# A change to a kernel

A Trainium2 kernel in Tile. Each change is traced through the code before it is run; then its result is given, and at the end why.

## The inputs

From the reference program:

~~~python
D_MODEL = 1024
BATCH = 1
SEQ = 1024
DEPTH = 2
DEC_BATCH = 8
DEC_SEQ = 4
PAST_LEN = 1024
PAGE_SIZE = 128
N_BRANCH = 4
BRANCH_W = D_MODEL // 2
POOL_WINDOWS = (2, 4, 8, 16)
POOL_GROUPS = len(POOL_WINDOWS)
POOL_GC = BRANCH_W // POOL_GROUPS
POOL_BUF = max(POOL_WINDOWS) - 1
SCONV_K = 3
CCONV_K = 31
HEAD_DK = 64
HEAD_DV = 2 * HEAD_DK
N_HEADS = BRANCH_W // HEAD_DV
ATTN_SCALE = HEAD_DK ** -0.5
ROPE_THETA = 10000.0
Q_BLOCK = 128
EPS = 1e-6
IN_SIZES = (BRANCH_W, 3 * BRANCH_W, 2 * BRANCH_W, N_HEADS * 2 * HEAD_DK, N_HEADS * 2 * HEAD_DK, N_HEADS * HEAD_DV, N_BRANCH * BRANCH_W, N_BRANCH * D_MODEL)
N_IN = sum(IN_SIZES)
kernel_name = 'hybrid_pool_conv_diffattn_step'
_drawn_inputs = setup_inputs
def setup_inputs(seed: int = 0) -> dict:
    key = jax.random.key(seed)
    ks = iter(jax.random.split(key, 32))
    def nrm(shape, sc):
        return jax.random.normal(next(ks), shape, jnp.float32) * sc
    n_pages = PAST_LEN // PAGE_SIZE
    n_used = DEC_BATCH * n_pages
    n_pool = n_used + n_used // 4
    page_table = jax.random.permutation(next(ks), n_pool)[:n_used].reshape(DEC_BATCH, n_pages).astype(jnp.int32)
    return {
        'x_prompt': nrm((BATCH, SEQ, D_MODEL), 1.0),
        'x_sample': nrm((DEC_BATCH, DEC_SEQ, D_MODEL), 1.0),
        'cache_k': nrm((DEPTH, n_pool, PAGE_SIZE, N_HEADS, 2, HEAD_DK), 1.0),
        'cache_v': nrm((DEPTH, n_pool, PAGE_SIZE, N_HEADS, HEAD_DV), 1.0),
        'page_table': page_table,
        'state_pool': nrm((DEPTH, DEC_BATCH, POOL_BUF, BRANCH_W), 1.0),
        'state_sconv': nrm((DEPTH, DEC_BATCH, SCONV_K - 1, BRANCH_W), 1.0),
        'state_cconv': nrm((DEPTH, DEC_BATCH, CCONV_K - 1, BRANCH_W), 0.5),
        'c_prompt': nrm((BATCH, D_MODEL), 1.0),
        'c_sample': nrm((DEC_BATCH, D_MODEL), 1.0),
        'w_ada': nrm((DEPTH, D_MODEL, 3 * D_MODEL), 0.5 * D_MODEL ** -0.5),
        'b_ada': nrm((DEPTH, 3 * D_MODEL), 0.01),
        'g_pre': 1.0 + nrm((DEPTH, D_MODEL), 0.05),
        'g_post': 1.0 + nrm((DEPTH, D_MODEL), 0.05),
        'w_in': nrm((DEPTH, D_MODEL, N_IN), D_MODEL ** -0.5),
        'w_pool': nrm((DEPTH, POOL_GROUPS, POOL_GC, POOL_GC), POOL_GC ** -0.5),
        'pool_scale': 1.0 + nrm((DEPTH, BRANCH_W), 0.1),
        'w_sconv': nrm((DEPTH, SCONV_K, BRANCH_W), SCONV_K ** -0.5),
        'w_cconv': nrm((DEPTH, CCONV_K, BRANCH_W), CCONV_K ** -0.5),
        'b_cconv': nrm((DEPTH, BRANCH_W), 0.01),
        'g_cnorm': 1.0 + nrm((DEPTH, BRANCH_W), 0.05),
        'b_cnorm': nrm((DEPTH, BRANCH_W), 0.01),
        'lambda_qk': nrm((DEPTH, 4, HEAD_DK), 0.1),
        'g_subln': 1.0 + nrm((DEPTH, HEAD_DV), 0.05),
        'w_branch': nrm((DEPTH, N_BRANCH, BRANCH_W, D_MODEL), BRANCH_W ** -0.5),
        'w_o': nrm((DEPTH, D_MODEL, D_MODEL), D_MODEL ** -0.5),
    }
def setup_inputs(seed=0):
    import zlib
    import numpy as np
    out = dict(_drawn_inputs(seed))
    spreads = {}
    factors = {'g_post': 2.696,
     'b_cconv': 8.0,
     'g_cnorm': 6.752,
     'b_cnorm': 59.437,
     'lambda_qk': 7.467,
     'g_subln': 6.191,
     'pool_scale': 4.757}
    for name, (base, spread) in spreads.items():
        noise = np.random.default_rng([zlib.crc32(name.encode()), seed]).standard_normal(out[name].shape)
        drawn = base * np.exp(spread * noise) if base else spread * noise
        out[name] = __import__('jax').numpy.asarray(drawn.astype(out[name].dtype))
    for name, factor in factors.items():
        out[name] = (out[name] * factor).astype(out[name].dtype)
    return out
~~~

## The kernel

This version passes the check below. Parts that the changes do not touch are left out, as marked.

~~~python
import math
from collections import deque
from contextlib import ExitStack
import concourse.bass as bass
import concourse.tile as tile
from concourse import mybir
from concourse._compat import with_exitstack
F32 = mybir.dt.float32
F32R = mybir.dt.float32r
BF16 = mybir.dt.bfloat16
I32 = mybir.dt.int32
AF = mybir.ActivationFunctionType
ALU = mybir.AluOpType
AX = mybir.AxisListType
P = 128
D = 1024
SEQ = 1024
DEPTH = 2
NB = 8
NT = 4
NS = NB * NT
T = SEQ + NS
TB = T // 3
NPR = SEQ - 2 * TB
KC = D // P
HD = 64
NH = 4
PAST = 1024
PAGE = 128
NPG = PAST // PAGE
NPOOL = NB * NPG + NB * NPG // 4
EPS = 1e-6
NEG = -1e30
NREG = 48
NORM_POOL = (2, 4)
NWA = 8
LATE = (1, 1)
HALVES = range(4), range(4, 8)
DI = (4, 2)
DY = ((14, 4), (6, 4))
GST = True
NOSYNC = mybir.DependencyInfo(mybir.DependencyClass.NoSync, mybir.DependencyReason.SCHED_ONLY)
O_A, O_B, O_C, O_HB = 0, 512, 1024, 1536
O_VAL, O_GL = 2048, 2560
O_Q, O_K, O_V = 3072, 3584, 4096
O_MG, O_MRG = 4608, 6656
BR_A, BR_B, BR_C, BR_D = 0, 1, 2, 3
MERGE_ORDER = (BR_A, BR_B, BR_D, BR_C)
def layer_units():
    at = lambda o, i: ("in", o + i * P)
# ... lines 51 to 65 left out
UNITS = layer_units()
NU = len(UNITS)
assert len(set(UNITS)) == NU == 108
VEC = {}
_o = 0
for _n, _w in (("b_ada", 24), ("g_pre", 8), ("g_post", 8), ("pool_scale", 4), ("w_sconv", 12),
               ("w_cconv", 124), ("b_cconv", 4), ("g_cnorm", 4), ("b_cnorm", 4), ("g_subln", 1)):
    VEC[_n] = (_o, _w)
    _o += _w
NVEC = _o
CST = {}
_o = 0
for _n, _w in (("ident", 128), ("maskdec", 32), ("sel", 64), ("ptab", 60), ("map", 2), ("mask", 128)):
    CST[_n] = (_o, _w)
    _o += _w
NCST = _o
@with_exitstack
def step_kernel(ctx, tc, xT, wst, wada, kc, vc, ptab, stp, sts, stc, cT, vecs, wpool, lamqk, cst, rope,
                y_o, k_o, v_o, pp_o, sp_o, cp_o, ps_o, ss_o, cs_o):
    nc = tc.nc
    ve, sc, gp, te, sp = nc.vector, nc.scalar, nc.gpsimd, nc.tensor, nc.sync
    dq = sc
    class Pool:
        def __init__(self, name, side=None, bufs=1, **kw):
            self.g = tc.tile_pool(name=name, bufs=bufs, side=side, **kw)
            self.p = self.g.__enter__()
        def __call__(self, tag, *dims, rows=P, bufs=None, dt=F32):
            return self.p.tile([rows, *dims], dt, tag=tag, name=f"{tag}_t", bufs=bufs)
        def close(self):
            self.g.__exit__(None, None, None)
    LEFT, RIGHT = "left", "right"
    def R(ap):
        return ap.bitcast(F32R)
    const = Pool("const", LEFT)
    cs = const("cs", CST["mask"][0])
    identr, maskr = const("identr", P), const("maskr", P)
    vec = const("vec", DEPTH, NVEC)
    ones = const("ones", P)
    epsc = const("epsc", 1)
    scs = const("scs", KC, 32)
    modT = [const(f"modT{l}", 24, 9) for l in range(DEPTH)]
    Am = const("Am", KC, 9)
    GG = const("GG", KC, 9)
    lamt = const("lamt", 4)
    nlam = [const(f"nlam{l}", 1) for l in range(DEPTH)]
    lamrow = [const(f"lamrow{l}", 1) for l in range(DEPTH)]
    hv = const("hv", DEPTH, 14)
    pt = const.p.tile([1, NB * NPG], I32, tag="pt", name="pt_t")
    sml = const("sml", 4, 8)
    decs = const("decs", 8)
    wp = Pool("wp", LEFT)
    dram = Pool("dram", space=bass.MemoryType.DRAM)
    xmid = dram("xmid", P, KC, TB, rows=3)
    ysp = dram("ysp", 4, P, T, rows=2 * DEPTH)
    csp = dram("csp", 4, P, T, rows=DEPTH)
    psA = Pool("psA", bufs=2, space=bass.MemoryType.PSUM)
    psm = {"M": None, "i": 0}
    def mm():
        i = psm["i"]
        psm["i"] += 1
        if psm["M"] is not None and i % 5 >= 2:
            return psm["M"]("m2", 512, bufs=3)[:, 0:TB]
        return psA("mm", 512)[:, 0:TB]
    def ms(n=512):
        return psA("ms", 512)[:, 0:n]
    def cv(name, l, i=0, n=1):
        o, _ = VEC[name]
        return vec[:, l, o + i:o + i + n]
    def cc(name, rows=P):
        o, w = CST[name]
        return cs[:rows, o:o + w]
    ident = cc("ident")
    class Ring:
        def __init__(self, pool, nst, nhl):
            self.pool, self.nst, self.nhl = pool, nst, nhl
            self.q, self.fin, self.st, self.hl = [], [], {}, {}
            self.own, self.dest, self.queue = [], {}, sp
            self.nd = self.ns = 0
        def add(self, src):
            self.q.append(src)
            self.fin.append(False)
            return len(self.q) - 1
        def load(self, t):
            self.queue.dma_start(out=t, in_=self.q[self.nd])
            self.st[self.nd] = t
            self.nd += 1
        def pump(self, upto, eng=None, load=True):
            while True:
                while load and self.nd < min(len(self.q), self.ns + self.nst):
# ... lines 155 to 175 left out
        def get(self, i):
            assert i in self.hl, (i, self.ns, self.nd)
            return self.hl[i]
        def done(self, i, eng=None, ahead=2):
            self.fin[i] = True
            del self.hl[i]
            self.pump(i + ahead, eng)
    NST, NHL = 2, 3
    rmain = Ring(wp, NST, NHL)
    last_mm = [None]
    def pace(inst, on=None):
        on = on or last_mm[0]
        if on is not None:
            tc.add_manual_dep(inst.ins, on.ins.name, NOSYNC, reason="pacing")
    def gemm(out, pairs, first=True, last=True, hook=None, on=None):
        n = len(pairs)
        for i, (lh, rh) in enumerate(pairs):
            last_mm[0] = m = te.matmul(out=out, lhsT=R(lh), rhs=R(rh), start=first and i == 0, stop=last and i == n - 1)
            if on and i == 0:
                pace(m, on)
            if hook and i % 8 == 7 and i < n - 1:
                hook()
    def three(wh, wl, xh, xl, ks, c0, n):
        c = slice(c0, c0 + n)
        return [(w[:, k], x[:, k, c]) for w, x in ((wh, xh), (wl, xh), (wh, xl)) for k in ks]
    side, fill, later, nxt = deque(), deque(), deque(), deque()
    def step_side(n=1):
        for _ in range(n):
            while side:
                try:
                    next(side[0])
                    break
                except StopIteration:
                    side.popleft()
    def skip(n):
        for _ in range(n):
            yield
    def drain_side():
        while side:
            step_side()
    def step_fill(n):
        for _ in range(n):
            if fill:
                fill.popleft()[1]()
    def drain_fill(tag=None):
        while fill and (tag is None or any(t == tag for t, _ in fill)):
            fill.popleft()[1]()
    def after_item():
        while later:
            later.popleft()()
        while nxt:
            later.append(nxt.popleft())
    def flush():
        after_item()
        after_item()
    def ada_prep(ct):
        gp.memset(scs, 0.0)
        c = scs[:, :, 0:9]
        sc.activation(out=c, in_=ct, func=AF.Tanh, scale=0.5)
        ve.scalar_tensor_tensor(out=c, in0=c, scalar=1.0, in1=ct, op0=ALU.add, op1=ALU.mult)
        ve.tensor_scalar(out=c, in0=c, scalar1=0.5, scalar2=None, op0=ALU.mult)
    def ada_mm(acc, k, w):
        c = 32 * (k % 4)
        te.matmul(out=acc[c:c + 32], lhsT=scs[:, k], rhs=w, start=k < 4, stop=k >= 4)
    def ada_unit(ring, idx, kh, acc):
        parts = ring.get(idx)
        for k in range(4):
            ada_mm(acc, 4 * kh + k, parts[k // 2][:, (k % 2) * 512:(k % 2) * 512 + 512])
        ring.done(idx, ahead=3)
    def ada_close(l, n, acc, m18):
        pb = ms().rearrange("p (a b) -> p a b", b=P)
        sc.activation(out=m18, in_=acc, func=AF.Copy)
        for j in range(4):
            tr = te.transpose(out=pb[:, j], in_=m18[:, j * P:(j + 1) * P], identity=ident)
        m = modT[l][:, 4 * n:4 * n + 4]
        b = cv("b_ada", l, 4 * n, 4).unsqueeze(2).to_broadcast([P, 4, 9])
        ve.tensor_reduce(out=m, in_=pb.rearrange("p a (c r) -> p a r c", r=32)[:, :, 0:9], axis=AX.X, op=ALU.add)
        ve.tensor_tensor(out=m, in0=m, in1=b, op=ALU.add)
        return tr
    def make_A(l, k=0, n=KC):
        g = cv("g_pre", l, k, n).unsqueeze(2).to_broadcast([P, n, 9])
        ve.scalar_tensor_tensor(out=Am[:, k:k + n], in0=modT[l][:, 8 + k:8 + k + n], scalar=1.0, in1=g, op0=ALU.add, op1=ALU.mult)
    def make_G(l):
        g = cv("g_post", l, 0, 8).unsqueeze(2).to_broadcast([P, 8, 9])
        ve.tensor_tensor(out=GG, in0=modT[l][:, 16:24], in1=g, op=ALU.mult)
    def samp(m):
        return m[:, :, 1:9].unsqueeze(2).to_broadcast([P, KC, NT, NB])
    def scols(ap):
        return ap.rearrange("p k (t b) -> p k t b", b=NB)
    def npr(b):
        return TB if b < 2 else NPR
    def two(t):
        return [t[:, 0], t[:, 1]]
    def rstd_of(x, n, scale, dg, pb=None):
        w = max(w_ for w_ in (P, TB // 4, 64) if n % w_ == 0)
        m = n // w
        pc = ms(m)[:w]
        for j in range(m):
            te.matmul(out=pc[:, j:j + 1], lhsT=x[:, j * w:(j + 1) * w], rhs=ones[:, 0:1], start=True, stop=True)
        r = const("rsm", 8, bufs=2)[:w, 0:m]
        sc.activation(out=r, in_=pc, func=AF.Sqrt, bias=epsc[:w], scale=scale)
        ve.reciprocal(out=r, in_=r)
        rs = [r] if len(dg) == 1 else [const(f"rsm{i}", 8)[:w, 0:m] for i in range(2)]
        if len(dg) == 2:
            ve.tensor_copy(out=R(rs[0]), in_=r)
            ve.tensor_tensor(out=R(rs[1]), in0=r, in1=rs[0], op=ALU.subtract)
        cast = R if len(dg) == 2 else lambda ap: ap
        for r, d in zip(rs, dg):
            d = d[:w].rearrange("p (j t) -> p j t", t=w)
            ve.tensor_tensor(out=cast(d), in0=ident[:w, :w].unsqueeze(1).to_broadcast([w, m, w]),
                             in1=r.unsqueeze(2).to_broadcast([w, m, w]), op=ALU.mult)
        pb = ms(n) if pb is None else pb
        for i, d in enumerate(dg):
            te.matmul(out=pb, lhsT=cast(ones[:w]), rhs=cast(d[:w]), start=i == 0, stop=i == len(dg) - 1)
        return pb
    def sumsq(x, t, acc):
        for i in range(2):
            k = slice(4 * i, 4 * i + 4)
            o = t[:, k] if t.shape[1] == KC else t
            sc.activation(out=o, in_=x[:, k], func=AF.Square)
            ve.tensor_reduce(out=acc[:, i], in_=o.rearrange("p k n -> p n k"), axis=AX.X, op=ALU.add)
        ve.tensor_tensor(out=acc[:, 0], in0=acc[:, 0], in1=acc[:, 1], op=ALU.add)
        return acc[:, 0]
    def norm_apply(l, b, x, t, rs, hh, hl, pool=(), ks=range(KC)):
        n = npr(b)
        if b == 2:
            ts = t[:, :, n:]
            ve.tensor_tensor(out=ts, in0=x[:, :, n:], in1=rs[:, n:].unsqueeze(1).to_broadcast([P, KC, NS]), op=ALU.mult)
            gp.tensor_tensor(out=scols(ts), in0=scols(ts), in1=samp(Am), op=ALU.mult)
            gp.tensor_tensor(out=scols(ts), in0=scols(ts), in1=samp(modT[l][:, 0:8]), op=ALU.add)
            sc.activation(out=R(hh[:, :, n:]), in_=ts, func=AF.Copy)
            gp.tensor_tensor(out=R(hl[:, :, n:]), in0=ts, in1=hh[:, :, n:], op=ALU.subtract)
        for k in ks:
            shift = modT[l][:, k, 0:1]
            tk, hk = t[:, k, :n], hh[:, k, :n]
            if k in pool:
                gp.tensor_tensor(out=tk, in0=x[:, k, :n], in1=rs[:, :n], op=ALU.mult)
                gp.tensor_scalar(out=tk, in0=tk, scalar1=Am[:, k, 0:1], scalar2=shift, op0=ALU.mult, op1=ALU.add)
                sc.activation(out=R(hk), in_=tk, func=AF.Copy)
                gp.tensor_tensor(out=R(hl[:, k, :n]), in0=tk, in1=hk, op=ALU.subtract)
            else:
                ve.scalar_tensor_tensor(out=tk, in0=x[:, k, :n], scalar=Am[:, k, 0:1], in1=rs[:, :n], op0=ALU.mult, op1=ALU.mult)
                sc.activation(out=R(hk), in_=tk, func=AF.Identity, bias=shift)
                ve.scalar_tensor_tensor(out=R(hl[:, k, :n]), in0=tk, scalar=shift, in1=hk, op0=ALU.add, op1=ALU.subtract)
    def h_tiles():
        return [hpool(f"hh{b}", KC, TB) for b in range(3)], [hpool(f"hl{b}", KC, TB) for b in range(3)]
    pages = {}
    def page(i):
        if i in pages:
            return pages[i]
        r = sp.value_load(pt[0:1, i:i + 1], min_val=0, max_val=NPOOL - 1)
        if len(pages) < NREG:
            pages[i] = r
        return r
    def setup(mk):
        sp.dma_start(out=mk, in_=cst[:, CST["mask"][0]:])
        sp.dma_start(out=vec, in_=vecs)
        sp.dma_start(out=pt, in_=ptab)
        gp.memset(ones, 1.0)
        gp.memset(epsc, EPS)
        ve.tensor_copy(out=R(identr), in_=ident)
        ve.tensor_copy(out=R(maskr), in_=mk)
    def setup_lambda(l, lq):
        lam_init = 0.8 - 0.6 * math.exp(-0.3 * l)
        sp.dma_start(out=lq, in_=lamqk[l].unsqueeze(0).to_broadcast([P, 4, HD]))
        ve.tensor_tensor(out=lq[:, 0:2], in0=lq[:, 0::2], in1=lq[:, 1::2], op=ALU.mult)
        ve.tensor_reduce(out=lamt[:, 0:2], in_=lq[:, 0:2], axis=AX.X, op=ALU.add)
        sc.activation(out=lamt[:, 2:4], in_=lamt[:, 0:2], func=AF.Exp)
        ve.tensor_tensor(out=lamt[:, 0:1], in0=lamt[:, 3:4], in1=lamt[:, 2:3], op=ALU.subtract)
        ve.tensor_scalar(out=nlam[l], in0=lamt[:, 0:1], scalar1=-lam_init, scalar2=None, op0=ALU.add)
        ve.tensor_scalar(out=lamrow[l], in0=cc("map")[:, 1:2], scalar1=nlam[l], scalar2=cc("map")[:, 0:1], op0=ALU.mult,
                         op1=ALU.add)
        for o, name, f, w in ((0, "pool_scale", 0.5, 4), (4, "g_cnorm", 0.5, 4), (8, "b_cnorm", 0.5, 4),
                              (12, "g_subln", 0.5 * (1.0 - lam_init), 1)):
            ve.tensor_scalar(out=hv[:, l, o:o + w], in0=cv(name, l, 0, w), scalar1=f, scalar2=None, op0=ALU.mult)
    ada_q, ada_tail = deque(), deque()
    def layer(l, pos, hh, hl, begun, psB):
        vdone, gdone, kqdone = [False] * NH, [False] * NH, [0] * NH
        def weights(i, n=P):
            return [w.rearrange("p (k n) -> p k n", n=n) for w in rmain.get(i)]
        def drive(units, sides=1, fills=(0,), order=None, begun={}):
            items = order or [(u, b) for u in range(len(units)) for b in range(3)]
            for n, (u, b) in enumerate(items):
                key, ev = units[u]
                i = pos[key]
                wh, wl = weights(i)
                pb, ks = (begun[u, b], HALVES[1]) if (u, b) in begun else (mm(), range(KC))
                gemm(pb, three(wh, wl, hh[b], hl[b], ks, 0, TB), first=(u, b) not in begun, hook=step_side if sides else None)
                ev(b, pb)
                after_item()
# ... lines 366 to 369 left out
                if sides:
                    step_side()
                step_fill(fills[n % len(fills)])
        qp_ = Pool(f"qp{l}", LEFT, reuse_waits="tile")
        ep = Pool(f"ep{l}", RIGHT, reuse_waits="tile")
        knew, qsv = ep("knew", NH, NS), ep("qsv", NH, NS)
        vnew, gds = ep("vnew", NH, P, rows=NS), ep("gds", NH, NS)
        wn, fin, qf = ep("wn", P), ep("fin", 64), ep("qf", 64)
        for t, n in (("rop", 4 * TB), ("tbb", T), ("vcm", T)):
            qp_(t, n)
# ... lines 380 to 386 left out
        def ev_rope(h, is_k):
            st = {}
            def ev(b, pb):
                if b == 0:
                    t = qp_("rop", 4 * TB) if is_k or h else qp_("tbb", T)
                    st["t"] = t.rearrange("p (a b) -> p a b", b=TB)
                sw, rr = st["t"][:, 2 + b % (2 if is_k or h else 1)], st["t"][:, b % 2]
# ... lines 394 to 431 left out
            def ev(b, pb):
                if b == 0:
                    st["t"] = qp_("vcm", T)
                vcm = st["t"]
                c = slice(b * TB, (b + 1) * TB)
                sc.activation(out=vcm[:, c], in_=pb, func=AF.Copy)
                gp.dma_start(out=v_o[l, h, :, c], in_=vcm[:, c])
                nxt.append(tr((0, 2, 5)[b], (2, 5, 8)[b]))
            return ev
        def ev_gate_d(h):
            def ev(b, pb):
                if b == 0:
                    gdt[h] = gq("gd", T)
                gd = gdt[h]
                th = gq("bth", TB, bufs=2)
                sc.activation(out=th, in_=pb, func=AF.Tanh, scale=0.5)
                ve.scalar_tensor_tensor(out=gd[:, b * TB:(b + 1) * TB], in0=th, scalar=1.0, in1=pb, op0=ALU.add, op1=ALU.mult)
                if b == 2:
                    sc.activation(out=gds[:, h], in_=gd[:, SEQ:], func=AF.Copy)
                    gdone[h] = True
            return ev
        def attn(h):
            E = [[ep(f"e{2 * i + j}", 1024) for j in range(2)] for i in range(2)]
            wt = [ep(f"e{4 + i}", 4, 256) for i in range(4)]
            od, msq = ep("od", 1056), ep("ms", 1024)
            def wtp(lo, k):
                return wt[2 * lo + k // 4][:, k % 4]
            def a_part(qb):
# ... lines 460 to 462 left out
                S = [psS(f"s{j}", 1024) for j in range(2)]
# ... lines 464 to 489 left out
            def t_part(qb):
                e0 = E[qb % 2][0]
                if qb % 2 == 0:
                    for lo in range(2):
                        gp.memset(wtp(lo, qb + 1)[:, 0:P], 0.0)
                c = slice((qb % 2) * P, (qb % 2) * P + P)
                for k0 in range(0, qb + 1, 4):
                    n = min(4, qb + 1 - k0)
                    pb = ms().rearrange("p (a b) -> p a b", b=P)
                    for k in range(n):
                        te.transpose(out=pb[:, k], in_=e0[:, (k0 + k) * P:(k0 + k + 1) * P], identity=ident)
                    hi, lo = wt[k0 // 4][:, :n, c], wt[2 + k0 // 4][:, :n, c]
                    sc.activation(out=R(hi), in_=pb[:, :n], func=AF.Copy)
                    ve.tensor_tensor(out=R(lo), in0=pb[:, :n], in1=hi, op=ALU.subtract)
            def pv(s):
                pb = ms(256)
                pr = []
                for k in range(2 * s + 2):
                    pr += [(vh[:, k], wtp(0, k)), (vh[:, k], wtp(1, k)), (vl[:, k], wtp(0, k))]
                gemm(pb, pr)
                sc.activation(out=od[:, s * 256:s * 256 + 256], in_=pb, func=AF.Copy)
                sc.activation(out=msq[:, s * 256:s * 256 + 256], in_=pb, func=AF.Square)
            for qb in range(10):
                if qb >= 4 and qb % 2 == 0:
                    pv(qb // 2 - 2)
                while qb >= 5 and kqdone[h] < 2 or qb >= 7 and not vdone[h]:
                    yield
                if qb >= 2:
                    t_part(qb - 2)
                    yield
                if qb < 8:
                    yield from a_part(qb)
                    yield
            yield
            pv(3)
            yield
            while not gdone[h]:
                yield
            o = od[:, :SEQ]
            for i in range(2):
                c = slice(i * 512, i * 512 + 512)
                dg = ep(f"e{i}", 1024)
                rs = rstd_of(msq[:, c], 512, 1.0 / P, two(dg.rearrange("p (i n) -> p i n", i=2)))
                ve.tensor_tensor(out=o[:, c], in0=o[:, c], in1=rs, op=ALU.mult)
                ve.scalar_tensor_tensor(out=o[:, c], in0=o[:, c], scalar=hv[:, l, 12:13], in1=gdt[h][:, c], op0=ALU.mult, op1=ALU.mult)
            gp.dma_start(out=ysp[2 * l + 1, h, :, 0:SEQ], in_=o)
        def decode(p):
            ring = [ep(f"e{i}", 1024) for i in (0, 1, 2, 3, 4, 5, 7)]
            if p == 0 and GST:
                ring.append(gq("gd", T)[:, 0:1024])
            spare = ep("od", 1056)[:, 0:1024]
            pad = ep("e6", 1024)
            S = psS("s0", 1024)
            tiles = [(kc, [(b + 4 * y, 4 * hf + j) for j in range(4)]) for hf in range(2) for b in range(4) for y in range(2)]
            tiles += [(vc, [(4 * bh + j, pg) for j in range(4)]) for pg in range(NPG) for bh in range(2)]
            bufs = {}
            def load(buf):
                i = len(bufs)
                if i < 32:
                    bufs[i] = buf
                    cache, pages_ = tiles[i]
                    for j, (b, pg) in enumerate(pages_):
                        r = page(b * NPG + pg)
                        sp.dma_start(out=buf[:, j * 256:(j + 1) * 256],
                                     in_=cache[l][bass.ds(r, 1), p].rearrange("a p n -> p (a n)"))
            def again(i):
                if not (bufs[i] is spare and len(bufs) >= 16):
                    load(bufs[i])
            def strided(t, rows, o, dims):
                f = t[rows]
                return bass.AP(tensor=f.tensor, offset=f.offset + o, ap=[f.ap[0], *dims])
            for t in ring + [spare]:
                load(t)
# ... lines 563 to 612 left out
            for g0 in (0, 4):
# ... lines 614 to 619 left out
                ve.tensor_tensor(out=wd[:, g0:g0 + 4].rearrange("p g (u q) -> p (g u) q", q=NT), in0=w[:, 0], in1=t, op=ALU.add)
            pb = ms(P)[:NS]
            te.transpose(out=pb, in_=pt_[:, 1024:1056], identity=ident)
            w = pb.rearrange("p (x a g j q) -> p j x a g q", x=2, a=2, g=4, j=2)
            t = tmpd[:NS, 0:64].rearrange("p (x a g q) -> p x a g q", x=2, a=2, g=4)
            wv = wn[:NS].rearrange("p (g l a x q) -> p l x a g q", g=4, l=2, a=2, x=2)[:, 0]
            for x in range(2):
                sc.activation(out=t[:, x], in_=w[:, 1, x], func=AF.Copy)
                ve.tensor_tensor(out=wv[:, x], in0=w[:, 0, x], in1=t[:, x], op=ALU.add)
            def pads(pg):
                w = pad[:, 256 * (pg % 4):256 * (pg % 4) + 256]
                src = wd[:, pg].rearrange("p (x b q) -> p x b q", x=2, q=NT)
                sc.activation(out=strided(w, slice(0, P), 0, [[4, 2], [32, 8], [1, 4]]), in_=src, func=AF.Copy)
                return w
            load(ep("od", 1056)[:, 0:1024])
            nw = [pads(pg) for pg in range(3)]
            yield
            yield
            O = psS("s0", 1024)[:, 0:256]
            te.matmul(out=O, lhsT=wn[:NS], rhs=vnew[:, 2 * p:2 * p + 2].rearrange("p a b -> p (a b)"), start=True, stop=False)
            for pg in range(NPG):
                w = nw[pg]
                for bh in (1, 0):
                    v = bufs[16 + 2 * pg + bh]
                    for j in range(3, -1, -1):
                        c = 32 * (4 * bh + j) - 8 * bh
                        te.matmul(out=O[32 * j:32 * j + 32], lhsT=w[:, c:c + 32], rhs=v[:, j * 256:(j + 1) * 256],
                                  start=False, stop=bh == 0 and pg == NPG - 1)
                for bh in range(2):
                    load(bufs[16 + 2 * pg + bh])
                if pg + 3 < NPG:
                    nw.append(pads(pg + 3))
                yield from skip(DY[p][1])
            sc.activation(out=osb, in_=O, func=AF.Copy)
            yield
            pb = ms(64)
            for x in range(2):
                te.matmul(out=pb[:, 32 * x:32 * x + 32], lhsT=osb[:, x * P:(x + 1) * P], rhs=cc("sel")[:, 32 * x:32 * x + 32],
                          start=x == 0, stop=x == 1, skip_group_check=True)
            sc.activation(out=fin, in_=pb, func=AF.Copy)
            sqd, rsd = wn[:, 0:64], wn[:, 64:128]
            sc.activation(out=sqd, in_=pb, func=AF.Square)
            yield
            ve.tensor_tensor(out=fin, in0=fin, in1=rstd_of(sqd, 64, 1.0 / P, [rsd]), op=ALU.mult)
            ve.scalar_tensor_tensor(out=fin, in0=fin, scalar=hv[:, l, 12:13],
                                    in1=gds[:, 2 * p:2 * p + 2].rearrange("p a b -> p (a b)"), op0=ALU.mult, op1=ALU.mult)
            for x in range(2):
                gp.dma_start(out=ysp[2 * l + 1, 2 * p + x, :, SEQ:], in_=fin[:, 32 * x:32 * x + 32])
        bt = {}
        def ub_cols(b):
            return [(slice(2 + b * TB, 2 + b * TB + npr(b)), slice(0, npr(b)))] + \
                ([(slice(1042, 1074), slice(NPR, TB))] if b == 2 else [])
        def ev_bc(c):
            def ev(b, pb):
                if b == 0:
                    bt["u"] = qp_("rop", 4 * TB)[:, :1074]
                    gp.memset(bt["u"][:, 0:2], 0.0)
                    dq.dma_start(out=bt["u"][:, 1026:1042], in_=sts[l, :, c])
                for d_, s_ in ub_cols(b):
                    sc.activation(out=bt["u"][:, d_], in_=pb[:, s_], func=AF.Copy)
            return ev
        def ev_bh(c):
            def ev(b, pb):
# ... lines 683 to 693 left out
                if b == 2:
                    jobs.append((t[:, SEQ:], 1026, 8))
                for dst, o_, s_ in jobs:
                    n = dst.shape[1]
                    ve.tensor_scalar(out=dst, in0=u[:, o_:o_ + n], scalar1=w[0], scalar2=None, op0=ALU.mult)
                    for k in (1, 2):
                        ve.scalar_tensor_tensor(out=dst, in0=u[:, o_ + k * s_:o_ + k * s_ + n], scalar=w[k], in1=dst,
                                                op0=ALU.mult, op1=ALU.add)
            return ev
        def ev_bb(c):
            def ev(b, pb):
                t = bt["t"][:, b * TB:(b + 1) * TB]
                ve.tensor_tensor(out=t, in0=t, in1=pb, op=ALU.mult)
            return ev
        def ev_gate_b(c):
            def ev(b, pb):
                th = gq("bth", TB, bufs=2)
                t = bt["t"][:, b * TB:(b + 1) * TB]
                sc.activation(out=th, in_=pb, func=AF.Tanh, scale=0.5)
                ve.scalar_tensor_tensor(out=th, in0=th, scalar=1.0, in1=pb, op0=ALU.add, op1=ALU.mult)
                ve.scalar_tensor_tensor(out=t, in0=th, scalar=0.5, in1=t, op0=ALU.mult, op1=ALU.mult)
                if b == 2:
                    gp.dma_start(out=ysp[2 * l, c], in_=bt["t"])
            return ev
        def win(o, i, ev):
            return (("in", o + i * P), ev)
# ... lines 720 to 756 left out
        qp_.close()
        cpool = Pool(f"cp{l}", LEFT, bufs=2, reuse_waits="tile")
        gpool = Pool(f"gp{l}", LEFT, reuse_waits="tile")
        sg = gpool("sg", T)
        u_a, ga = gpool("ua", 1191), [gpool(f"ga{i}", T) for i in range(2)]
        s_a = [gpool("sa", 1191), gpool("sb", 1191)]
        def ev_gl(c):
            def ev(b, pb):
                s = sg[:, b * TB:(b + 1) * TB]
                sc.activation(out=s, in_=pb, func=AF.Tanh, scale=0.5)
                gp.tensor_scalar(out=s, in0=s, scalar1=0.5, scalar2=0.5, op0=ALU.mult, op1=ALU.add)
            return ev
# ... lines 769 to 789 left out
            def samples():
                a = st["a"] = cpool("acc", T)
                us = u[:, 1054:1326]
                for i in (0, 16):
                    prd = gpool("prd", 16, 31)
                    v = bass.AP(tensor=us.tensor, offset=us.offset + i, ap=[us.ap[0], [1, 16], [8, 31]])
                    wb = cv("w_cconv", l, c * 31, 31).unsqueeze(1).to_broadcast([P, 16, 31])
                    ve.tensor_tensor(out=prd, in0=v, in1=wb, op=ALU.mult)
                    ve.tensor_reduce(out=a[:, SEQ + i:SEQ + i + 16], in_=prd, axis=AX.X, op=ALU.add)
                ve.tensor_scalar(out=a[:, SEQ:], in0=a[:, SEQ:], scalar1=cv("b_cconv", l, c), scalar2=None, op0=ALU.add)
            def tap(k):
                def f():
                    a, v = st["a"][:, 0:SEQ], u[:, k:k + SEQ]
                    if k == 0:
                        ve.tensor_scalar(out=a, in0=v, scalar1=w(0), scalar2=cv("b_cconv", l, c), op0=ALU.mult, op1=ALU.add)
                    else:
                        pace(ve.scalar_tensor_tensor(out=a, in0=v, scalar=w(k), in1=a, op0=ALU.mult, op1=ALU.add))
                    if k == 30:
                        gp.dma_start(out=csp[l, c], in_=st["a"])
                return f
# ... lines 810 to 812 left out
        FR = (2,)
# ... lines 814 to 824 left out
        sc.activation(out=R(wph), in_=wps4, func=AF.Copy)
        ve.tensor_tensor(out=R(wpl), in0=wps4, in1=wph, op=ALU.subtract)
        dh, dl = mx("dh", T), mx("dl", T)
        adone = [False] * 4
        def ev_gate_a(c):
            def ev(b, pb):
                g = ga[c % 2][:, b * TB:(b + 1) * TB]
                sc.activation(out=g, in_=pb, func=AF.Tanh, scale=0.5)
                ve.scalar_tensor_tensor(out=g, in0=g, scalar=1.0, in1=pb, op0=ALU.add, op1=ALU.mult)
            return ev
# ... lines 835 to 880 left out
        psM = psm["M"] = Pool(f"psM{l}", space=bass.MemoryType.PSUM)
# ... lines 882 to 894 left out
        m18 = mp("m18", 512)
        lnp = None
        def ada_side():
            while ada_tail:
                ada_tail.popleft()()
            if ada_q:
                idx, l_, n, kh = ada_q.popleft()
                if kh == 0:
                    ada_side.acc = psM("ada", 512)
                acc = ada_side.acc
                ada_unit(rmain, idx, kh, acc)
                if kh == 1:
                    ada_tail.append(lambda: ada_close(l_, n, acc, m18))
        def ev_mrg(th):
            def ev(b, pb):
                sc.activation(out=th[:, b * TB:(b + 1) * TB], in_=pb, func=AF.Tanh, scale=0.5)
            return ev
        def reload(c, which):
            r = lnp("rld", T, bufs=2)
            dq.dma_start(out=r, in_=ysp[2 * l + which, c])
            sc.activation(out=R(yh[:, c]), in_=r, func=AF.Copy)
            ve.tensor_tensor(out=R(yl[:, c]), in0=r, in1=yh[:, c], op=ALU.subtract)
        def layernorm():
            for b in range(3):
                cl = slice(b * TB, (b + 1) * TB)
                x, t = lnp("lx", 4, TB), lnp("lt", 4, TB)
                s1, s2 = lnp("ls1", TB), lnp("ls2", TB)
                dq.dma_start(out=x, in_=csp[l, :, :, cl].rearrange("c p n -> p c n"))
                yield from skip(6)
                ve.tensor_reduce(out=s1, in_=x.rearrange("p k n -> p n k"), axis=AX.X, op=ALU.add)
                yield from skip(3)
                pb = ms(TB)
                te.matmul(out=pb, lhsT=ones, rhs=s1, start=True, stop=True)
                ve.scalar_tensor_tensor(out=x, in0=pb.unsqueeze(1).to_broadcast([P, 4, TB]), scalar=-1.0 / 512, in1=x,
                                        op0=ALU.mult, op1=ALU.add)
                sc.activation(out=t, in_=x, func=AF.Square)
                ve.tensor_reduce(out=s2, in_=t.rearrange("p k n -> p n k"), axis=AX.X, op=ALU.add)
                yield from skip(6)
                rs = rstd_of(s2, TB, 1.0 / 512, [lnp("ls1", TB), lnp("ls3", TB)])
                ve.tensor_tensor(out=x, in0=x, in1=rs.unsqueeze(1).to_broadcast([P, 4, TB]), op=ALU.mult)
                for c in range(4):
                    sc.activation(out=t[:, c], in_=x[:, c], func=AF.Tanh, bias=hv[:, l, 8 + c:9 + c], scale=hv[:, l, 4 + c:5 + c])
                    ve.tensor_scalar(out=x[:, c], in0=x[:, c], scalar1=cv("g_cnorm", l, c), scalar2=cv("b_cnorm", l, c),
                                     op0=ALU.mult, op1=ALU.add)
                ve.scalar_tensor_tensor(out=x, in0=t, scalar=1.0, in1=x, op0=ALU.add, op1=ALU.mult)
                gp.dma_start(out=csp[l, :, :, cl].rearrange("c p n -> p c n"), in_=x)
                yield from skip(3)
        def ev_gate_c(c):
            st = {}
            def ev(b, pb):
                if b == 0:
                    st["x"] = lnp("rld", T, bufs=2)
                    dq.dma_start(out=st["x"], in_=csp[l, c])
                cl = slice(b * TB, (b + 1) * TB)
                th = lnp("ls1", TB) if b % 2 else lnp("ls2", TB)
                x = st["x"][:, cl]
                sc.activation(out=th, in_=pb, func=AF.Tanh, scale=0.5)
                ve.scalar_tensor_tensor(out=th, in0=th, scalar=1.0, in1=pb, op0=ALU.add, op1=ALU.mult)
                ve.scalar_tensor_tensor(out=x, in0=th, scalar=0.25, in1=x, op0=ALU.mult, op1=ALU.mult)
                sc.activation(out=R(yh[:, c, cl]), in_=x, func=AF.Copy)
                ve.tensor_tensor(out=R(yl[:, c, cl]), in0=x, in1=yh[:, c, cl], op=ALU.subtract)
            return ev
        split = []
        def split_merged(d):
            if not split:
                split.extend(h_tiles())
            for b in range(3):
                mh, ml = split[0][b][:, d], split[1][b][:, d]
                m = mg[:, d, b * TB:(b + 1) * TB]
                sc.activation(out=R(mh), in_=m, func=AF.Copy, scale=0.5)
                ve.scalar_tensor_tensor(out=R(ml), in0=m, scalar=0.5, in1=mh, op0=ALU.mult, op1=ALU.subtract)
        for mi, n in enumerate(MERGE_ORDER):
            if n == BR_C:
                drain_side()
# ... lines 969 to 997 left out
            if mi == 0:
                drain_fill()
                cpool.close()
                lnp = Pool(f"lnp{l}", LEFT, reuse_waits="tile")
            if mi < 2:
                for c in range(4):
# ... lines 1004 to 1007 left out
        flush()
        lnp.close()
        mp.close()
        yp.close()
# ... lines 1012 to 1023 left out
        for b in range(3):
            n = npr(b)
            ob, xb = op("ob", KC, TB, bufs=2), op("xb", KC, TB)
            gp.dma_start(out=xb, in_=(xT if l == 0 else xmid)[b])
            ssq = op("ssq", TB)
            for d in range(KC):
                wh, wl = weights(wo[d])
                pb = mm()
                gemm(pb, three(wh, wl, mh[b], ml[b], range(KC), 0, TB))
                sc.activation(out=ob[:, d, :n], in_=pb[:, :n], func=AF.Copy, scale=GG[:, d, 0:1])
                if b == 2:
                    sc.activation(out=ob[:, d, n:], in_=pb[:, n:], func=AF.Copy)
                s_ = ssq if d == 0 else op("sq", TB, bufs=2)
                sc.activation(out=s_, in_=pb, func=AF.Square)
                if d:
                    (gp if d < KC - 1 else ve).tensor_tensor(out=ssq, in0=ssq, in1=s_, op=ALU.add)
                if b == 2:
                    rmain.done(wo[d])
            if b == 2:
                ve.tensor_tensor(out=scols(ob[:, :, n:]), in0=scols(ob[:, :, n:]), in1=samp(GG), op=ALU.mult)
            rs = rstd_of(ssq, TB, 1.0 / D, two(op("acc", 2, TB)), psM("ada", 512)[:, 0:TB])
            for d in range(0, KC, 2):
                o_, x_ = ob[:, d:d + 2], xb[:, d:d + 2]
                ve.tensor_tensor(out=o_, in0=o_, in1=rs.unsqueeze(1).to_broadcast([P, 2, TB]), op=ALU.mult)
                (gp if d % 4 else ve).tensor_tensor(out=x_, in0=x_, in1=o_, op=ALU.add)
            if not last:
                gp.dma_start(out=xmid[b], in_=xb)
                rs = rstd_of(sumsq(xb, ob, op("acc", 2, TB)), TB, 1.0 / D, two(op("acc", 2, TB)))
                for t, x in zip(nh, "hl"):
                    t.append(hpool(f"h{x}{b}", KC, TB))
                norm_apply(l + 1, b, xb, ob, rs, nh[0][b], nh[1][b])
            else:
                for d in range(0, KC, 4):
                    sp.dma_start(out=y_o[b][:, d:d + 4], in_=xb[:, d:d + 4])
        wop.close()
        op.close()
        psM.close()
        psm["M"] = None
        return nh
    with tc.manual_schedule(engines={mybir.EngineType.SP}):
        hpool = Pool("h", LEFT, reuse_waits="tile")
        h = h_tiles()
        sx = Pool("sx", RIGHT, reuse_waits="tile")
        xb0, accs = [sx(f"x{b}", KC, TB) for b in range(3)], [sx(f"acc{b}", 2, TB) for b in range(3)]
        tx = sx("tx", 4, TB)
        su = Pool("su", RIGHT, reuse_waits="tile")
        wa, m18 = {}, su("m18", 512)
        ct = su("ct", KC, 9)
        sp.dma_start(out=ct, in_=cT)
        def ada_load(n):
            for kq in range(4):
                wa[n, kq] = su("wa", 2, 512, bufs=NWA)
                sp.dma_start(out=wa[n, kq], in_=wada[0, n, kq])
        def ada_first(n, acc):
            for k in range(KC):
                ada_mm(acc, k, wa[n, k // 2][:, k % 2])
            return ada_close(0, n, acc, m18)
        def rstd_x(b):
            a = accs[b]
            pb = rstd_of(a[:, 0], TB, 1.0 / D, [a[:, 1]])
            sc.activation(out=a[:, 0], in_=pb, func=AF.Copy)
        for b in range(2):
            sp.dma_start(out=xb0[b], in_=xT[b])
        sp.dma_start(out=cs, in_=cst[:, :CST["mask"][0]])
        ada_load(0)
        setup(su("mk", P))
        ada_load(2)
        ada_prep(ct)
        pos = []
        adas = [(0, n, kh) for n in (4, 5) for kh in range(2)] + [(1, n, kh) for n in range(6) for kh in range(2)]
        for l in range(DEPTH):
            po = {}
            for i_, u in enumerate(UNITS[:NU - KC]):
                po[u] = rmain.add(wst[l, i_])
                if l == 0 and u[0] == "in" and u[1] >= O_MRG and u[1] // P % 2:
# ... lines 1099 to 1103 left out
        for b in range(2):
            sumsq(xb0[b], tx, accs[b])
        ada_first(0, psA("mm", 512))
        rstd_x(0)
# ... lines 1108 to 1115 left out
        ada_load(3)
        psB, begun = Pool("psB", bufs=4, space=bass.MemoryType.PSUM), {}
        sb = [p_(t, 512)[:, 0:TB] for p_, t, n in ((psB, "b", 4), (psA, "mm", 2)) for _ in range(n)]
        for n in (1, 3):
            tr = ada_first(n, ms())
        make_A(0, 4, 4)
        for b in range(2):
            if b:
                sumsq(xb0[2], tx, accs[2])
                rstd_x(2)
            norm_apply(0, b, xb0[b], xb0[b], accs[b][:, 0], h[0][b], h[1][b], NORM_POOL, HALVES[0])
# ... lines 1127 to 1142 left out
_OUT_SHAPES = [
# ... lines 1144 to 1147 left out
def _consts():
    import numpy as np
    c = np.zeros((P, NCST), np.float32)
    def put(name, a):
        o, w = CST[name]
        c[:a.shape[0], o:o + w] = a
# ... lines 1154 to 1160 left out
    ob, ox = r // 32 + 4 * (r % 16 // 8), r % 8 // 4
# ... lines 1162 to 1166 left out
    put("ptab", np.tile(np.array(pt, np.float32).reshape(1, 60), (P, 1)))
# ... lines 1168 to 1172 left out
    rope = np.stack([np.tile(cos, (4, 1)), np.concatenate([-sin, sin, -sin, sin], 0)])
# ... lines 1174 to 1216 left out
    yt = o[0].transpose(0, 3, 2, 1).reshape(T, D)
# ... lines 1218 to 1228 left out
_INS = ["xT", "wst", "wada", "kc", "vc", "ptab", "stp", "sts", "stc", "cT", "vecs", "wpool", "lamqk", "cst", "rope"]
def kernel(**inputs):
# ... lines 1231 to 1238 left out
    for name in _INS:
        a = _np.ascontiguousarray(laid[name])
        arrays[f"in_{name}_dram"] = a
        args.append(nc.dram_tensor(f"in_{name}_dram", a.shape, _mybir.dt.from_np(a.dtype), kind="ExternalInput").ap())
    for i, shape in enumerate(_OUT_SHAPES):
        args.append(nc.dram_tensor(f"out_{i}_dram", shape, F32, kind="ExternalOutput").ap())
# ... lines 1245 to 1249 left out
~~~

## The check

Each version is built for the chip and then run in the instruction-level simulator with its race detector on. The run must end, and the outputs must be finite and agree with the reference within bounds. A version can fail by a data race, a semaphore race, a deadlock, NaN or inf, wrong values, a read of memory that it has not written, or a refusal by the build. The simulator fills memory that was never written with NaN and refuses most reads of bytes that still belong to an earlier tile. Tile gives a tile its slot at its first write; tiles of one tag take their slots in the order in which the code first writes them, while other ready work may be reordered; a deadlock over slots is found when the kernel is built.

## Change 1, to the kernel above

~~~diff
--- before.py
+++ after.py
@@ -101,7 +101,6 @@
     identr, maskr = const("identr", P), const("maskr", P)
     vec = const("vec", DEPTH, NVEC)
     ones = const("ones", P)
-    epsc = const("epsc", 1)
     scs = const("scs", KC, 32)
     modT = [const(f"modT{l}", 24, 9) for l in range(DEPTH)]
     Am = const("Am", KC, 9)
@@ -267,26 +266,17 @@
     def two(t):
         return [t[:, 0], t[:, 1]]
     def rstd_of(x, n, scale, dg, pb=None):
-        w = max(w_ for w_ in (P, TB // 4, 64) if n % w_ == 0)
-        m = n // w
-        pc = ms(m)[:w]
-        for j in range(m):
-            te.matmul(out=pc[:, j:j + 1], lhsT=x[:, j * w:(j + 1) * w], rhs=ones[:, 0:1], start=True, stop=True)
-        r = const("rsm", 8, bufs=2)[:w, 0:m]
-        sc.activation(out=r, in_=pc, func=AF.Sqrt, bias=epsc[:w], scale=scale)
-        ve.reciprocal(out=r, in_=r)
-        rs = [r] if len(dg) == 1 else [const(f"rsm{i}", 8)[:w, 0:m] for i in range(2)]
-        if len(dg) == 2:
-            ve.tensor_copy(out=R(rs[0]), in_=r)
-            ve.tensor_tensor(out=R(rs[1]), in0=r, in1=rs[0], op=ALU.subtract)
-        cast = R if len(dg) == 2 else lambda ap: ap
-        for r, d in zip(rs, dg):
-            d = d[:w].rearrange("p (j t) -> p j t", t=w)
-            ve.tensor_tensor(out=cast(d), in0=ident[:w, :w].unsqueeze(1).to_broadcast([w, m, w]),
-                             in1=r.unsqueeze(2).to_broadcast([w, m, w]), op=ALU.mult)
         pb = ms(n) if pb is None else pb
-        for i, d in enumerate(dg):
-            te.matmul(out=pb, lhsT=cast(ones[:w]), rhs=cast(d[:w]), start=i == 0, stop=i == len(dg) - 1)
+        if dg:
+            hi, lo = dg
+            sc.activation(out=R(hi), in_=x, func=AF.Copy, scale=scale)
+            ve.scalar_tensor_tensor(out=R(lo), in0=x, scalar=scale, in1=hi, op0=ALU.mult, op1=ALU.subtract)
+            for i in range(2):
+                te.matmul(out=pb, lhsT=R(ones), rhs=R(dg[i]), start=i == 0, stop=i == 1)
+        else:
+            te.matmul(out=pb, lhsT=ones, rhs=x, start=True, stop=True)
+            ve.tensor_scalar(out=pb, in0=pb, scalar1=scale, scalar2=None, op0=ALU.mult)
+        ve.tensor_scalar(out=pb, in0=pb, scalar1=EPS, scalar2=-0.5, op0=ALU.add, op1=ALU.pow)
         return pb
     def sumsq(x, t, acc):
         for i in range(2):
@@ -332,7 +322,6 @@
         sp.dma_start(out=vec, in_=vecs)
         sp.dma_start(out=pt, in_=ptab)
         gp.memset(ones, 1.0)
-        gp.memset(epsc, EPS)
         ve.tensor_copy(out=R(identr), in_=ident)
         ve.tensor_copy(out=R(maskr), in_=mk)
     def setup_lambda(l, lq):
@@ -657,10 +646,10 @@
                 te.matmul(out=pb[:, 32 * x:32 * x + 32], lhsT=osb[:, x * P:(x + 1) * P], rhs=cc("sel")[:, 32 * x:32 * x + 32],
                           start=x == 0, stop=x == 1, skip_group_check=True)
             sc.activation(out=fin, in_=pb, func=AF.Copy)
-            sqd, rsd = wn[:, 0:64], wn[:, 64:128]
+            sqd = wn[:, 0:64]
             sc.activation(out=sqd, in_=pb, func=AF.Square)
             yield
-            ve.tensor_tensor(out=fin, in0=fin, in1=rstd_of(sqd, 64, 1.0 / P, [rsd]), op=ALU.mult)
+            ve.tensor_tensor(out=fin, in0=fin, in1=rstd_of(sqd, 64, 1.0 / P, None), op=ALU.mult)
             ve.scalar_tensor_tensor(out=fin, in0=fin, scalar=hv[:, l, 12:13],
                                     in1=gds[:, 2 * p:2 * p + 2].rearrange("p a b -> p (a b)"), op0=ALU.mult, op1=ALU.mult)
             for x in range(2):
@@ -1080,7 +1069,7 @@
             return ada_close(0, n, acc, m18)
         def rstd_x(b):
             a = accs[b]
-            pb = rstd_of(a[:, 0], TB, 1.0 / D, [a[:, 1]])
+            pb = rstd_of(a[:, 0], TB, 1.0 / D, None)
             sc.activation(out=a[:, 0], in_=pb, func=AF.Copy)
         for b in range(2):
             sp.dma_start(out=xb0[b], in_=xT[b])
~~~

### Trace

1. Hunks in order.
   - `epsc` leaves the `const` pool.
   - `rstd_of` is rewritten. The `ms(m)` column sums, the tags `rsm`, `rsm0`, `rsm1` and the diagonals built from `ident` go. With `dg`, `hi, lo = dg` receive the scaled `x` as a float32r pair and two matmuls with `ones` fill `pb`. Without `dg`, one fp32 matmul fills it and a `tensor_scalar` scales it. Both forms end in an add and pow on VectorE, in place in PSUM.
   - The memset of `epsc` in `setup` goes.
   - `decode` drops `rsd` and passes `None`.
   - `rstd_x` passes `None`.

2. Leftover names. The printed reads of `epsc` were all inside the old `rstd_of`, as were the `rsm` tags. In `decode`, `wn[:, 64:128]` simply goes unused as scratch of `rstd_of`. No printed line reads a removed name.

3. Arithmetic. `ones` is 128 by 128, so `lhsT=ones` places the sum of `x` over the 128 partitions in every output row. Without `dg`, the result is (sum·scale + EPS)^-0.5. With `dg`, `hi` is the rounded x·scale and `lo` is x·scale − hi. Their sum carries the scale once, and the final line adds only EPS. With TB = 1056/3 = 352 the output takes 1408 bytes of a 2048-byte bank; in `attn`, n = 512 takes exactly 2048; in `decode`, n = 64 takes 256. The first matmul has `start=True` and the second accumulates over the same columns. Squares are nonnegative and EPS is positive, so pow receives a positive base. The values hold up.

4. Operand legality. Is the in-place VectorE write to PSUM allowed? It is fp32 with one PSUM tensor input, and the Trainium skill's page on PSUM allows 4-byte writes and at most one PSUM tensor input. In `decode`, `in0=fin` is SBUF and `in1` is PSUM, so one PSUM input again. `R(hi)` is written by ScalarE through the float32r view and `R(lo)` by VectorE through it. `ones` was already read as float32r on the old two-part path. No operand refusal follows from these lines.

5. Ordering in the same bank. The matmul writes `pb`, VectorE modifies it once or twice, and consumers then read it. All are accesses to one tracked tile, so Tile's dependencies place waits between them. In `rstd_x`, the matmul reads `a[:, 0]` and the later `sc.activation(out=a[:, 0], in_=pb)` overwrites it after `pb` is finished. That is a write after a read on one tile and is ordered. No race here.

6. A difference of structure remains. Previously `x` was consumed by the column-sum matmuls before anything was written into `dg`. Now the first write into `dg` is itself a read of `x`:
   `sc.activation(out=R(hi), in_=x, ...)`.
   The question at each caller is whether `x` and `dg` can compete for one slot.

7. `attn`: `x` is `msq[:, c]`, tag `ms` of `ep`. `dg` is `ep(f"e{i}", 1024)`, tags `e0` and `e1`. For i = 0, 1 the earlier E tiles have been transposed by the `t_part` calls before `pv(3)`, so their reads do not depend on the new tiles. Viewed as `(i n)` with i=2, 1024 columns give two 512-column halves matching `x`. This caller closes through different tags.

8. `layernorm`: `x` is `s2`, tag `ls2`. `dg` is a fresh `ls1` and `ls3`. The old `ls1` tile, `s1`, was last read by the matmul that yielded the mean, which precedes `s2`. For b = 0, 1, 2 the same holds. This caller closes.

9. Output stage, first call: `rstd_of(ssq, TB, 1.0 / D, two(op("acc", 2, TB)), psM("ada", 512)[:, 0:TB])`. `x` has tag `ssq`, `dg` has tag `acc`. At b = 0 `acc` is empty. At b = 1 and b = 2 its previous tile would be the last `dg`, finished by its two matmuls. This call alone closes.

10. Output stage, second call, taken in layer 0 where `not last` holds:
    `rs = rstd_of(sumsq(xb, ob, op("acc", 2, TB)), TB, 1.0 / D, two(op("acc", 2, TB)))`.
    Call A the tile handed to `sumsq` and B the tile made for `dg`. `sumsq` writes `acc[:, 0]` and `acc[:, 1]`, then returns `acc[:, 0]` of A, so `x` lives in A. B carries the same tag in the same pool. `Pool.__init__` has `bufs=1`, and `op("acc", ...)` gives no count, whereas `ob` and `sq` ask for `bufs=2`. The line opening `op` is among those left out. The printed explicit counts of two point to a default of one, and no printed line gives `acc` a second slot.

11. Hand run for b = 0 with one slot. The first `dg` uses the slot, its matmuls read it, and it is released. A takes the slot at its first `tensor_reduce`. The add writes A[:, 0]. The activation wants to write B[:, 0], B's first write, so B needs the slot. The slot is free only after A's release, and that release depends on all accessors of A. Those accessors include this same activation, reading `x`, and the following `scalar_tensor_tensor`, which reads `x` and also `hi` in B. The activation therefore waits on a release that waits on the activation. Reordering other ready work cannot break the cycle.

12. Did the old order escape it? There the matmuls reading `x` finished with A, `r` went into `rsm`, and only then was `dg` written from `ident` and `rs[i]`. A's accessors all preceded B's first write, so one slot was enough. The cycle is new with the moved read.

13. Could slices save it? `two` gives `B[:, 0]` and `B[:, 1]`, and `x` is `A[:, 0]`, but the slot is granted per tile and not per half. B's halves cannot take A's idle half. The question stays open against the change.

14. Remaining places. `decode` with `None` writes only a fresh `ms` PSUM tile while `sqd` sits in `wn`, so no SBUF slot is requested. `rstd_x` uses no new SBUF tile. Space shrinks in `const`, so no overflow arises.

15. Weighing. Arithmetic, PSUM rules and ordering hold. The one fault is the self-wait over tag `acc` in layer 0's output stage. It is present on every schedule provided `op` keeps one buffer per tag, and it would be met at build time before any value is computed. The forecast is a slot deadlock; the residual doubt is the unseen opening line of `op`.

Verdict before the run: it deadlocks (chance of passing: 8 in 100).

### Result

The version deadlocked.

~~~text
DeadlockException: Deadlock detected!
Tile xb_t_13722 (needed by I-13723, InstDMACopy from kernel.py::1016) is waiting for a slot of tag 'xb' of pool 'op0' (bufs=1); all of that tag's slots are held by xb_t_13433.
Tile acc_t_13688 (needed by I-13690, InstActivation from kernel.py::272) is waiting for a slot of tag 'acc' of pool 'op0' (bufs=1); all of that tag's slots are held by acc_t_13682.
Tile ob_t_14010 (needed by I-14039, InstActivation from kernel.py::1022) is waiting for a slot of tag 'ob' of pool 'op0' (bufs=2); all of that tag's slots are held by ob_t_13432, ob_t_13721.
Tile whi_t_14713 (needed by I-14715, InstActivation from kernel.py::171) is waiting for a slot of tag 'whi' of pool 'wp' (bufs=3); all of that tag's slots are held by whi_t_14222, whi_t_14258, whi_t_14407.
Tile wst_t_14717 (needed by I-14718, InstDMACopy from kernel.py::148) is waiting for a slot of tag 'wst' of pool 'wp' (bufs=2); all of that tag's slots are held by wst_t_14262, wst_t_14411.
Tile m2_t_14162 (needed by I-14163, InstMatmult from kernel.py::192) is waiting for a slot of tag 'm2' of pool 'psM0' (bufs=3); all of that tag's slots are held by m2_t_14014, m2_t_14042, m2_t_14132.
Tile mm_t_14228 (needed by I-14229, InstMatmult from kernel.py::192) is waiting for a slot of tag 'mm' of pool 'psA' (bufs=2); all of that tag's slots are held by mm_t_14072, mm_t_14102.
If the tiles on a line above must be live at the same time, raise bufs= for their tag or give some of them another tag.
  line 1234, in kernel: with _tile.TileContext(nc, schedule_with_timeline_sim=True) as tc:
~~~

## Trying a fix

Steps 10 and 11 found it: `acc_t_13688` is B, requested by activation I-13690 at line 272, and `acc_t_13682` is A, holding the one slot of `acc` in `op0` (bufs=1). The halves need other storage; the two idle `sq` slots supply it without new space.

~~~diff
--- before.py
+++ after.py
@@ -1038,5 +1038,5 @@
             if not last:
                 gp.dma_start(out=xmid[b], in_=xb)
-                rs = rstd_of(sumsq(xb, ob, op("acc", 2, TB)), TB, 1.0 / D, two(op("acc", 2, TB)))
+                rs = rstd_of(sumsq(xb, ob, op("acc", 2, TB)), TB, 1.0 / D, [op("sq", TB, bufs=2) for _ in range(2)])
                 for t, x in zip(nh, "hl"):
                     t.append(hpool(f"h{x}{b}", KC, TB))
~~~

The seven `sq` tiles of a block are last read by the adds into `ssq`, before the first normalisation, so both slots come free for `hi` and `lo`. Their matmuls release them before the next block needs them, and `acc` keeps only A. Shape and space stay the same. The remaining risk is a fault hidden behind the deadlock, such as a build refusal or accuracy of the PSUM `pow`, which the trace found sound. Chance of passing: 86 in 100.

The patched version was refused by the build.

~~~text
DOES NOT COMPILE: (TensorScalarPtr: I-175)Source Kernel "kernel:"File "kernel.py",line 279 [INTERNAL_ERROR] [NCC_IXCG864] ISA check failed
 6# 0x0000561AC200B59B in bin/walrus_driver
[cut]
~~~

### A second try, on top of the first

The first fault is gone: scheduling ends without a slot deadlock, and a build refusal that it hid now shows. The message, cut after frame 6, says that TensorScalarPtr I-175 of line 279 fails the ISA check. Counting from the activation at line 272, line 278 is the `mult` and line 279 the shared `op0=ALU.add, op1=ALU.pow`. The `mult` takes the same `pb` in place and is not the instruction named, so `ALU.pow` is the likely objection. Change 1 brought it in. A repair must supply the power -0.5 by instructions other than this one, while keeping the direct sum through `ones`: VectorE adds `EPS`, ScalarE takes `AF.Sqrt`, VectorE takes the reciprocal, as the original did. Adding on VectorE spares the removed `epsc`. The one helper serves every caller, and no other printed line uses `pow`.

~~~diff
--- before.py
+++ after.py
@@ -277,5 +277,7 @@
             te.matmul(out=pb, lhsT=ones, rhs=x, start=True, stop=True)
             ve.tensor_scalar(out=pb, in0=pb, scalar1=scale, scalar2=None, op0=ALU.mult)
-        ve.tensor_scalar(out=pb, in0=pb, scalar1=EPS, scalar2=-0.5, op0=ALU.add, op1=ALU.pow)
+        ve.tensor_scalar(out=pb, in0=pb, scalar1=EPS, scalar2=None, op0=ALU.add)
+        sc.activation(out=pb, in_=pb, func=AF.Sqrt)
+        ve.reciprocal(out=pb, in_=pb)
         return pb
     def sumsq(x, t, acc):
~~~

The `pow` instruction disappears, and the replacements are fp32 operations on one PSUM tile, ordered by Tile's dependencies. `AF.Sqrt` and the reciprocal were both in the passing kernel, and no tile is added. The new risks are that `Sqrt` and the reciprocal now write PSUM in place, that the extra ScalarE step changes the schedule, and that a left-out line still needs a removed name or meets another refusal. These look smaller than the evidence for the repair. Chance of passing: 84 in 100.

The patched version passed the check.

The run bears out both repairs together: with the `pow` gone the build accepts the version and the values agree; no run tested the `sq` hunk's values alone, and the patched version was not run on a chip. The patch cures both faults, giving up the one-instruction power and some freedom for the next block's `sq` writes. "`acc` keeps only A" is false: the first call's `dg` still uses it. "As the original did" fails for the add, then `bias=epsc[:w]` on ScalarE.

## Why change 1 failed

Under Tile's release scheme a slot is reused only after all accessors of its tile have finished, so an instruction cannot read one tile and make the first write of another that needs the same slot. Before the change, the small tile `r` separated the reads of `x` from the writes of `dg`.

The second rule comes from the build's ISA check: an instruction must have a form that the check accepts, whatever its arithmetic. The VectorE add and power on `pb` did not. Before the change, `AF.Sqrt` and `ve.reciprocal` did this work.

On a chip. The build stops while the instructions are being ordered, so no program exists and nothing reaches a chip.

The trace in hindsight. Steps 6, 10 and 11 decided the deadlock: the moved read of `x`, the shared tag, and the slot cycle at b = 0.

Step 7 is false where it says "the earlier E tiles have been transposed by the `t_part` calls". `t_part` takes `E[qb % 2][0]`, so it reads only `e0` and `e2`; the reads of `e1` likely lie in the left-out part of `a_part`. Its conclusion for `attn` still holds, since `x` has tag `ms`.

Step 10 inferred a single slot from the default of `Pool`, because the line opening `op` is left out; the message settles this.

Step 4 tested the memory spaces and the element size of the operands but not whether the build accepts `ALU.pow` there, and step 15's "The one fault" is false: the build refused that line once the deadlock was gone. The passing run supports the direct sum of step 3 and the ordering of step 5 for the patched version; the `pow` itself was never run.

To carry over. When a rewritten helper writes its scratch tile directly from its input, check every caller for an input and a scratch of the same tag, and count that tag's slots. An intermediate tile that the old helper used may have been what let one slot serve both. Check a newly used operation as well as its operands, since a deadlock can hide a build refusal.
